# A change to a kernel

A Trainium2 kernel in Tile for eight cores. Each change is traced through the code before it is run; then its result is given, and at the end why.

## The inputs

From the reference program:

~~~python
D_MODEL = 1024
BATCH = 1
SEQ = 1024
DEPTH = 1
GRID_W = 64
CTX_LEN = 256
N_MIXERS = 4
EPS = 1e-6
N_MOD = 6
FNET_GROUPS = 4
FNET_GROUP_DIM = D_MODEL // FNET_GROUPS
NA_HEADS = 16
NA_HEAD_DIM = D_MODEL // NA_HEADS
NA_WIN_ROWS = 8
NA_WIN_COLS = 16
SG_CHUNK = 128
SG_GROUPS = 4
SG_DIM = D_MODEL
SG_GROUP_DIM = SG_DIM // SG_GROUPS
ATT_HEADS = 16
ATT_KV_HEADS = 4
ATT_GROUP = ATT_HEADS // ATT_KV_HEADS
ATT_HEAD_DIM = D_MODEL // ATT_HEADS
ATT_Q_BLOCK = 128
ROPE_THETA = 10000.0
FFN_DIM = 2816
FFN_CONV = 3
kernel_name = "hybrid_interleaved_diffusion_trunk"
_drawn_inputs = setup_float32
def setup_float32(seed: int = 0) -> dict:
    key = jax.random.key(0)
    ks = iter(jax.random.split(key, 32))
    D = D_MODEL
    inv = D ** -0.5
    n_a, n_b, n_c, n_d = (_layers_using(m) for m in range(N_MIXERS))
    qkv_dim = (ATT_HEADS + 2 * ATT_KV_HEADS) * ATT_HEAD_DIM
    return {
        "x": _normal(next(ks), (BATCH, SEQ, D), 1.0),
        "c": _normal(next(ks), (BATCH, D), 1.0),
        "ctx": _normal(next(ks), (BATCH, CTX_LEN, D), 1.0),
        "c_ctx": _normal(next(ks), (D,), 1.0),
        "w_mod": _normal(next(ks), (DEPTH, D, N_MOD * D), 0.5 * inv),
        "b_mod": _normal(next(ks), (DEPTH, N_MOD * D), 0.01),
        "g_norm_mix": 1.0 + _normal(next(ks), (DEPTH, D), 0.02),
        "g_norm_ffn": 1.0 + _normal(next(ks), (DEPTH, D), 0.02),
        "w_ffn_up": _normal(next(ks), (DEPTH, D, 2 * FFN_DIM), inv),
        "w_ffn_conv": _normal(next(ks), (DEPTH, FFN_CONV, FFN_DIM), FFN_CONV ** -0.5),
        "b_ffn_conv": _normal(next(ks), (DEPTH, FFN_DIM), 0.01),
        "w_ffn_down": _normal(next(ks), (DEPTH, FFN_DIM, D), FFN_DIM ** -0.5),
        "w_fnet_out": _normal(next(ks), (n_a, D, D), inv),
        "w_na_qkv": _normal(next(ks), (n_b, D, 3 * D), inv),
        "na_rel_bias": _normal(next(ks), (n_b, NA_HEADS, 2 * NA_WIN_ROWS - 1, 2 * NA_WIN_COLS - 1), 0.1),
        "w_na_out": _normal(next(ks), (n_b, D, D), inv),
        "w_sg_in": _normal(next(ks), (n_c, D, 2 * SG_DIM), inv),
        "g_sg_v": 1.0 + _normal(next(ks), (n_c, SG_DIM), 0.02),
        "w_sg_spatial": _normal(next(ks), (n_c, SG_GROUPS, SG_CHUNK, SG_CHUNK), SG_CHUNK ** -0.5),
        "b_sg_spatial": 1.0 + _normal(next(ks), (n_c, SG_GROUPS, SG_CHUNK), 0.01),
        "w_sg_out": _normal(next(ks), (n_c, SG_DIM, D), SG_DIM ** -0.5),
        "w_att_qkv": _normal(next(ks), (n_d, D, qkv_dim), inv),
        "g_att_q": 1.0 + _normal(next(ks), (n_d, ATT_HEAD_DIM), 0.02),
        "g_att_k": 1.0 + _normal(next(ks), (n_d, ATT_HEAD_DIM), 0.02),
        "w_att_out": _normal(next(ks), (n_d, ATT_HEADS * ATT_HEAD_DIM, D), (ATT_HEADS * ATT_HEAD_DIM) ** -0.5),
        "g_final": 1.0 + _normal(next(ks), (D,), 0.02),
    }
def setup_float32(seed=0):
    import zlib
    import numpy as np
    out = dict(_drawn_inputs(seed))
    spreads = {}
    factors = {'b_mod': 5.031, 'g_norm_mix': 8.0, 'g_norm_ffn': 8.0, 'b_ffn_conv': 47.9, 'g_final': 8.168}
    for name, (base, spread) in spreads.items():
        noise = np.random.default_rng([zlib.crc32(name.encode()), seed]).standard_normal(out[name].shape)
        drawn = base * np.exp(spread * noise) if base else spread * noise
        out[name] = jnp.asarray(drawn.astype(out[name].dtype))
    for name, factor in factors.items():
        out[name] = (out[name] * factor).astype(out[name].dtype)
    return out
def setup_inputs():
    return {k: jnp.asarray(v).astype(jnp.bfloat16) for k, v in setup_float32(0).items()}
~~~

## The kernel

This version passes the check below.

~~~python
import numpy as np
import ml_dtypes
from concourse import mybir
import concourse.bass as bass
BF = mybir.dt.bfloat16
F32 = mybir.dt.float32
ACT = mybir.ActivationFunctionType
ALU = mybir.AluOpType
ENG = mybir.EngineType
EPS = 1e-6
L = 1024
D = 1024
FF = 2816
FC = FF // 8
MT = (128, 128, 96)
def input_shard_spec():
    eight = ("core_a", "core_b", "hbm")
    return {
        "x": (None, None, eight),
        "g_norm_mix": (None, None),
        "w_ffn_conv": (None, None, eight),
        "b_ffn_conv": (None, eight),
        "w_ffn_down": (None, None, ("core_b", "hbm")),
        "g_final": (("core_b", "hbm"),),
    }
def _trig(l, k):
    th = 2 * np.pi * ((l[..., None].astype(np.int64) * k) % L) / L
    return np.cos(th) / 32.0, np.sin(th) / 32.0
def _seq_odd():
    p = np.arange(128)[:, None]
    l = np.concatenate([2 * p + q for q in range(2)], axis=1)
    c, s = _trig(l, 2 * np.arange(256) + 1)
    return np.concatenate([c, s], axis=2).astype(ml_dtypes.bfloat16)
def _seq_even():
    p = np.arange(128)[:, None]
    l = np.concatenate([2 * p + q for q in range(2)], axis=1)
    c0, s0 = _trig(l, 4 * np.arange(129))
    c2, s2 = _trig(l, 4 * np.arange(128) + 2)
    return np.concatenate([c0, s0, c2, s2], axis=2).astype(ml_dtypes.bfloat16)
def _chan_basis():
    ch = np.arange(128)[:, None]
    j = np.arange(256)[None, :]
    th = 2 * np.pi * ((ch * j) % 256) / 256
    m = np.stack([np.cos(th), -np.sin(th)], axis=1) / 16.0
    return np.ascontiguousarray(m).astype(ml_dtypes.bfloat16)
def _misc():
    p = np.arange(128)
    return np.eye(128).astype(ml_dtypes.bfloat16)
def kernel(tc, ins, outs):
    nc = tc.nc
    out = outs[0]
    so_d = nc.inline_tensor(_seq_odd(), name="seq_odd")
    se_d = nc.inline_tensor(_seq_even(), name="seq_even")
    chan_d = nc.inline_tensor(_chan_basis(), name="chan_basis")
    misc_d = nc.inline_tensor(_misc(), name="misc_const")
    hrd = nc.dram_tensor("hrd", [8, 64, 256], BF)
    rg = [list(range(8))]
    mm = nc.tensor.matmul
    V, S, G, SP = nc.vector, nc.scalar, nc.gpsimd, nc.sync
    with (
        tc.sbuf_pool(name="sb", bufs=1) as sb,
        tc.psum_pool(name="pa", bufs=6) as pa,
        tc.psum_pool(name="pb", bufs=2) as pbk,
        tc.manual_schedule(),
    ):
        def bank(name, dt=F32):
            return pa.tile([128, 512 if dt == F32 else 1024], dt, name=name, tag="a")
        def ybank(name, dt=F32):
            return pbk.tile([128, 512 if dt == F32 else 1024], dt, name=name, tag="b")
        def tile(shape, dt, name):
            return sb.tile(shape, dt, name=name)
        def after(insts, *deps):
            for inst in insts if isinstance(insts, list) else [insts]:
                for d in deps:
                    tc.add_manual_dep(
                        inst.ins, d.ins.name,
                        mybir.DependencyInfo(mybir.DependencyClass.Sync, mybir.DependencyReason.DATA),
                        reason="pace")
            return insts
        xs = sb.tile([128, 8, 128], BF, name="xs", tag="x8")
        cv = tile([128, 8], BF, "cv")
        sodd = tile([128, 2, 512], BF, "sodd")
        seven = tile([128, 2, 514], BF, "seven")
        chanb = tile([128, 2, 2, 256], BF, "chanb")
        ident = tile([128, 128], BF, "ident")
        wma = tile([128, 8, 256], BF, "wma")
        wmb = tile([128, 1, 1024], BF, "wmb")
        wms = tile([128, 8, 256], BF, "wms")
        wmc = tile([128, 1, 1024], BF, "wmc")
        csp = tile([128, 1], BF, "csp")
        vecs = tile([64, 128], BF, "vecs")
        wout = sb.tile([128, 4, 8, 256], BF, name="wout", tag="w16")
        wu = tile([128, 8, 2, FC], BF, "wu")
        wd = tile([128, 22, 256], BF, "wd")
        cvw = tile([4, FC], BF, "cvw")
        gfb = tile([128, 256], BF, "gfb")
        ssum = tile([128, 8], F32, "ssum")
        ssall = tile([128, 8, 8], F32, "ssall")
        mao = tile([128, 2], F32, "mao")
        maa = tile([128, 8, 2], F32, "maa")
        MN = (8, 2, 8)
        mbo = [tile([128, n], F32, f"mbo{i}") for i, n in enumerate(MN)]
        mba = [tile([128, 8, n], F32, f"mba{i}") for i, n in enumerate(MN)]
        xr = tile([128, 8, 128], BF, "xr")
        pq = tile([128, 2, 1024], BF, "pq")
        pqr = tile([128, 8, 2, 128], BF, "pqr")
        hd = tile([128, 8, 128], BF, "hd")
        aT = tile([128, 4, 8, 2, 128], BF, "aT")
        hrow = tile([64, 2, 1024], BF, "hrow")
        hres = tile([128, 4, 256], BF, "hres")
        gt2s = tile([128, 2, 128], BF, "gt2s")
        mCx = tile([128, 2, 32, 4], BF, "mCx")
        gt2q = tile([128, 256], BF, "gt2q")
        mTa = [tile([128, 8, 4, 128], BF, f"mTa{m}") for m in range(2)]
        mTb = tile([128, 4, 6, 128], BF, "mTb")
        fins = [tile([128, 1, 8, 129], F32, f"fin{c}") for c in range(3)] + [tile([128, 2, 8, 64], F32, "fin3")]
        sal = tile([128, 8, 2], F32, "sal")
        xin = ins["x"][0].rearrange("(b p q) c -> p b q c", b=4, q=2)
        wmr = ins["w_mod"][0].rearrange("(p k) c -> p k c", k=8)
        pidg = G.partition_id()
        for h in range(2):
            SP.dma_start(out=xs[:, 4 * h:4 * h + 4], in_=xin[:, 2 * h:2 * h + 2])
        SP.dma_start(out=ident[:], in_=misc_d[:, :])
        SP.dma_start(out=cv[:], in_=ins["c"][0].rearrange("(p k) -> p k", k=8))
        SP.dma_start(out=vecs[56:64], in_=ins["g_norm_ffn"][0].rearrange("(n p) -> n p", p=128))
        wma_src = wmr[:, :, bass.ds(pidg * 256, 256)]
        for h in range(2):
            G.dma_start(out=wma[:, 4 * h:4 * h + 4], in_=wma_src[:, 4 * h:4 * h + 4])
        pid = SP.partition_id()
        sgn = tile([128, 2, 256], BF, "sgn")
        ones = tile([128, 128], BF, "ones")
        gpad = tile([128, 3, 1026], BF, "gpad")
        tmp = tile([128, 1], F32, "tmp")
        V.memset(ones[:], 1.0)
        V.memset(tmp[:], 0.0)
        epsc = tile([128, 1], F32, "epsc")
        V.memset(epsc[:], EPS)
        V.memset(gpad[:, :, 0:1026:1025], 0.0)
        def warm(n):
            w = ybank("warm")
            for _ in range(n):
                mm(w[:, 0:128], ones[:], ones[:], start=True, stop=True)
        shared = [ssall[:], maa[:], mba[0][:], mba[1][:], mba[2][:], xr[:], pqr[:], aT[:], hrd[:, :, :], gt2q[:]]
        shared += [mTa[0][:], mTa[1][:], mTb[:]] + [f[:] for f in fins] + [sal[:]]
        with tc.collective(replica_groups=rg, shared_outs=shared, sems=30) as cc:
            sems = iter(cc.sems)
            def bcast(dst, src, acquire, **kw):
                s = next(sems)
                inc = cc.remote_dma_broadcast_einops(dst, src, remote_sem=s, **kw)
                cc.wait_inc(s, inc, acquire=[acquire])
            S.activation(tmp[:], tmp[:], ACT.Silu)
            S.dma_start(out=vecs[0:48], in_=ins["b_mod"][0].rearrange("(n p) -> n p", p=128))
            S.dma_start(out=vecs[48:56], in_=ins["g_norm_mix"][0].rearrange("(n p) -> n p", p=128))
            warm(24)
            cs = tile([128, 8], BF, "cs")
            junk = tile([128, 128], BF, "junk")
            junk2 = tile([128, 128], BF, "junk2")
            pidv = V.partition_id()
            st = {}
            for k in (0, 1, 4, 5):
                st[k] = V.scalar_tensor_tensor(
                    junk2[:], xs[:, k], 1.0 / D, xs[:, k], ALU.mult, ALU.mult, accum_out=ssum[:, k:k + 1])
            for k in (2, 3, 6, 7):
                st[k] = S.activation(junk[:], xs[:, k], ACT.Square, scale=D ** -0.5, accum_out=ssum[:, k:k + 1])
            S.activation(cs[:], cv[:], ACT.Silu)
            S.activation(tmp[:], epsc[:], ACT.Abs_reciprocal_sqrt)
            after(SP.dma_start(out=sodd[:], in_=so_d[:, :, :]), st[5])
            SP.dma_start(out=seven[:], in_=se_d[:, :, :])
            SP.dma_start(out=chanb[:, 0], in_=chan_d[:, :, :])
            bcast(ssall[:], ssum[:], ssall[:], repeat="R p f -> S p R f")
            bcast(xr[:], xs[:], xr[:], rearrange="R p S c -> S p R c")
            warm(25)
            map_ = bank("map")
            for j in range(2):
                for k in range(8):
                    mm(map_[:, j:j + 1], wma[:, k, 128 * j:128 * (j + 1)], cs[:, k:k + 1],
                       start=(k == 0), stop=(k == 7))
            vps_ = bank("vecp", BF)
            nc.tensor.transpose(vps_[:, 0:64], vecs[:], ident[0:64, 0:64])
            V.tensor_copy(csp[:], cs[:, bass.ds(pidv, 1)])
            sstot = tile([128, 8], F32, "sstot")
            V.tensor_reduce(sstot[:], ssall[:].rearrange("p r k -> p k r"), mybir.AxisListType.X, ALU.add)
            rs1 = tile([128, 8], F32, "rs1")
            S.activation(rs1[:], sstot[:], ACT.Abs_reciprocal_sqrt, bias=epsc[:])
            maoi = S.activation(mao[:], map_[:, 0:2], ACT.Copy)
            vcol = tile([128, 64], F32, "vcol")
            S.activation(vcol[:], vps_[:, 0:64], ACT.Copy)
            bcast(maa[:], mao[:], maa[:], repeat="R p f -> S p R f")
            def load_wmb():
                return SP.dma_start(out=wmb[:], in_=wmr[:, bass.ds(pid, 1), 2048:3072])
            def load_wms():
                return SP.dma_start(out=wms[:], in_=wmr[:, :, bass.ds(pid * 256 + 3072, 256)])
            def load_wmc():
                return SP.dma_start(out=wmc[:], in_=wmr[:, bass.ds(pid, 1), 5120:6144])
            wor = ins["w_fnet_out"][0].rearrange("(k p) (b c) -> p b k c", p=128, b=4)
            wur = ins["w_ffn_up"][0].rearrange("(k p) c -> p k c", p=128)
            def load_wout(b, h):
                return SP.dma_start(out=wout[:, b, 4 * h:4 * h + 4], in_=wor[:, b, 4 * h:4 * h + 4])
            def load_wout2(b, j):
                return SP.dma_start(out=wout[:, b, j:j + 2], in_=wor[:, b, j:j + 2])
            def load_wu(k, w):
                return SP.dma_start(
                    out=wu[:, k:k + 2, w], in_=wur[:, k:k + 2, bass.ds(pid * FC + FF * w, FC)])
            after(load_wout(0, 0), maoi)
            load_wmb()
            SP.dma_start(out=cvw[0:3], in_=ins["w_ffn_conv"][0])
            SP.dma_start(out=cvw[3:4], in_=ins["b_ffn_conv"][:, :])
            dpre = tile([128, 4], F32, "dpre")
            G.tensor_scalar(dpre[:, 0:1], vcol[:, bass.ds(pidg + 8, 1)], 1.0, None, ALU.add)
            G.tensor_copy(dpre[:, 1:2], vcol[:, bass.ds(pidg + 48, 1)])
            G.tensor_scalar(dpre[:, 2:3], vcol[:, bass.ds(pidg + 48, 1)], -1.0, None, ALU.mult)
            G.tensor_copy(dpre[:, 3:4], vcol[:, bass.ds(pidg, 1)])
            xn = tile([128, 8, 128], BF, "xn")
            for q in range(4, 6):
                S.activation(xn[:, q], xs[:, q], ACT.Copy, scale=rs1[:, q:q + 1])
            V.tensor_tensor(
                xn[:, 0:4], xs[:, 0:4], rs1[:, 0:4].unsqueeze(2).to_broadcast([128, 4, 128]), ALU.mult)
            for q in range(6, 8):
                V.tensor_scalar(xn[:, q], xs[:, q], rs1[:, q:q + 1], None, ALU.mult)
            G.memset(sgn[:, :, 0:256:2], 1.0)
            G.memset(sgn[:, :, 1:256:2], -1.0)
            G.tensor_tensor(chanb[:, 1], chanb[:, 0], sgn[:], ALU.mult)
            xo = tile([128, 4, 128], BF, "xo")
            xe = tile([128, 4, 128], BF, "xe")
            xee = tile([128, 2, 128], BF, "xee")
            xeo = tile([128, 2, 128], BF, "xeo")
            xoi = V.tensor_tensor(xo[:], xn[:, 0:4], xn[:, 4:8], ALU.subtract)
            V.tensor_tensor(xe[:], xn[:, 0:4], xn[:, 4:8], ALU.add)
            V.tensor_tensor(xee[:], xe[:, 0:2], xe[:, 2:4], ALU.add)
            V.tensor_tensor(xeo[:], xe[:, 0:2], xe[:, 2:4], ALU.subtract)
            po_c, po_s, pe_c, pe_s = bank("po_c"), bank("po_s"), bank("pe_c"), bank("pe_s")
            nxo = tile([128, 2, 128], BF, "nxo")
            S.activation(nxo[:], xo[:, 2:4], ACT.Copy, scale=-1.0)
            def odd0(dst, c0):
                for q in range(2):
                    mm(dst[:, 0:256], xo[:, q], sodd[:, q, c0:c0 + 256], start=(q == 0), stop=False)
            def odd1(dst, c1, r, other, stop):
                for q in range(2):
                    mm(dst[:, r:256:2], other[:, q], sodd[:, q, c1 + r:c1 + 256:2], start=False,
                       stop=(stop and q == 1))
            odd0(po_c, 0)
            odd0(po_s, 256)
            odd1(po_s, 0, 0, xo[:, 2:4], False)
            odd1(po_c, 256, 1, xo[:, 2:4], False)
            odd1(po_c, 256, 0, nxo, True)
            odd1(po_s, 0, 1, nxo, True)
            dcol = tile([128, 3], F32, "dcol")
            maf = maa[:].rearrange("p r j -> p (r j)")
            for i in range(2):
                V.scalar_tensor_tensor(
                    dcol[:, i:i + 1], maf[:, bass.ds(pidv + 8, 1)], dpre[:, 0:1], dpre[:, i + 1:i + 2], ALU.add, ALU.mult)
            V.tensor_scalar(dcol[:, 2:3], maf[:, bass.ds(pidv, 1)], dpre[:, 3:4], 32.0, ALU.add, ALU.mult)
            for dst, src, a, b in (
                (pe_c[:, 0:257:2], xee, 0, 129), (pe_c[:, 1:257:2], xeo, 258, 386),
                (pe_s[:, 0:257:2], xee, 129, 258), (pe_s[:, 1:257:2], xeo, 386, 514),
            ):
                for q in range(2):
                    mm(dst, src[:, q], seven[:, q, a:b], start=(q == 0), stop=(q == 1))
            dp, dn = dcol[:, 0:1], dcol[:, 1:2]
            P, Q = pq[:, 0], pq[:, 1]
            Pv = P.rearrange("c (b q p) -> c q b p", b=4, q=2)
            Qv = Q.rearrange("c (b q p) -> c q b p", b=4, q=2)
            def two(ap):
                return ap.rearrange("c (b p) -> c b p", b=2)
            def rev(ps, hi):
                return two(ps[:, hi:hi - 256:-1] if hi >= 256 else ps[:, hi::-1])
            S.activation(Pv[:, 1, 0:2], two(po_c[:, 0:256]), ACT.Copy, scale=dp)
            S.activation(Pv[:, 1, 2:4], rev(po_c, 255), ACT.Copy, scale=dp)
            S.activation(Pv[:, 0, 0:2], two(pe_c[:, 0:256]), ACT.Copy, scale=dp)
            S.activation(Pv[:, 0, 2:4], rev(pe_c, 256), ACT.Copy, scale=dp)
            ev1 = S.activation(P[:, 0:1], pe_c[:, 0:1], ACT.Identity, scale=dp, bias=dcol[:, 2:3])
            V.tensor_scalar(Qv[:, 1, 0:2], two(po_s[:, 0:256]), dp, None, ALU.mult)
            V.tensor_scalar(Qv[:, 1, 2:4], rev(po_s, 255), dn, None, ALU.mult)
            V.tensor_scalar(Qv[:, 0, 0:2], two(pe_s[:, 0:256]), dp, None, ALU.mult)
            ev2 = V.tensor_scalar(Qv[:, 0, 2:4], rev(pe_s, 256), dn, None, ALU.mult)
            bcast(pqr[:], pq[:].rearrange("p q (s t) -> p q s t", s=8), pqr[:], rearrange="R p q S t -> S p R q t")
            load_wout2(0, 4)
            load_wout2(0, 6)
            load_wout(1, 0)
            def mods(i):
                w, nj = (wmb, wms, wmc)[i], MN[i]
                mbp = ybank("mbp")
                for j in range(nj):
                    nk = w.shape[1]
                    for k in range(nk):
                        mm(mbp[:, j:j + 1], w[:, k, 128 * j:128 * (j + 1)], csp[:] if nk == 1 else cs[:, k:k + 1],
                           start=(k == 0), stop=(k == nk - 1))
                mi = S.activation(mbo[i][:], mbp[:, 0:nj], ACT.Copy)
                bcast(mba[i][:], mbo[i][:], mba[i][:], repeat="R p f -> S p R f")
                return mi
            def mod_cols(i, c0, n, dt=F32):
                mB = tile([128, n], dt, f"mB{i}")
                if i == 1:
                    src = mba[i][:].rearrange("p r j -> p (r j)")
                else:
                    red = tile([128, n], F32, f"red{i}")
                    V.tensor_reduce(red[:], mba[i][:].rearrange("p r j -> p j r"), mybir.AxisListType.X, ALU.add)
                    src = red[:]
                V.tensor_tensor(mB[:], src, vcol[:, c0:c0 + n], ALU.add)
                return mB
            xtp = bank("xtp", BF)
            for k in range(8):
                nc.tensor.transpose(xtp[:, 128 * k:128 * (k + 1)], xr[:, k], ident[:])
            mods(0)
            warm(20)
            after(load_wout(1, 1), ev1, ev2)
            for b in range(2, 4):
                for h in range(2):
                    load_wout(b, h)
            load_wms()
            load_wmc()
            load_wu(0, 0)
            cw = tile([128, 3, 4], F32, "cw")
            cp = bank("cp")
            for m, n in enumerate(MT):
                mm(cp[0:n, 4 * m:4 * m + 4], cvw[:, 128 * m:128 * m + n], ident[0:4, 0:4],
                   start=True, stop=True)
            xT = tile([128, 1024], BF, "xT")
            V.tensor_copy(xT[:], xtp[:])
            V.tensor_copy(cw[:, 0:2].rearrange("p m j -> p (m j)"), cp[:, 0:8])
            V.tensor_copy(cw[0:96, 2], cp[0:96, 8:12])
            warm(3)
            fT = tile([128, 8, 128], BF, "fT")
            for h in range(4):
                if h == 2:
                    mA = mod_cols(0, 16, 8)
                fp = bank("fp")
                for jj in range(2):
                    j = 2 * h + jj
                    n = 0
                    for i in range(2):
                        for s in range(2):
                            mm(fp[:, 128 * jj:128 * (jj + 1)], chanb[:, i, s, 128 * jj:128 * (jj + 1)],
                               pqr[:, 2 * h + i, s], start=(n == 0), stop=(n == 3))
                            n += 1
                fo = fT[:, 2 * h:2 * h + 2].rearrange("p a b -> p (a b)")
                if h % 2 == 0:
                    S.activation(fo, fp[:, 0:256], ACT.Copy)
                else:
                    V.tensor_copy(fo, fp[:, 0:256])
            hT = tile([128, 8, 128], BF, "hT")
            hsq = tile([128, 8, 128], BF, "hsq")
            kb = {(w, m, hh): None for (w, m) in ((0, 0), (0, 1), (0, 2)) for hh in range(2)}
            aTv = aT[:].rearrange("c g (b q) o p -> c g o b p q", q=2)
            def up(ps, w, m, n, k, hh):
                mm(ps[0:n, :], wu[:, k, w, 128 * m:128 * m + n],
                   aTv[:, k // 2, k % 2, 2 * hh:2 * hh + 2], start=(k == 0), stop=(k == 7))
            def kstep(k):
                for i, (w, m, hh) in enumerate(kb):
                    if i == 3:
                        aux(k)
                    if kb[w, m, hh] is None:
                        kb[w, m, hh] = bank("kb")
                    up(kb[w, m, hh], w, m, MT[m], k, hh)
            hn = tile([128, 8, 128], BF, "hn")
            rsc = tile([128, 1], BF, "rsc")
            hTs = []
            def ymm(yp, o, a, b):
                for j in range(a, b):
                    mm(yp[:, 0:128], wout[:, o // 2, j, 128 * (o % 2):128 * (o % 2) + 128], fT[:, j],
                       start=(j == 0), stop=(j == 7))
            for o0, cutj in ((0, 6), (2, 8), (4, 8), (6, 8)):
                yps2 = [(bank if o0 % 4 else ybank)("yp") for _ in range(2)]
                if cutj < 8:
                    for i in range(2):
                        ymm(yps2[i], o0 + i, 0, cutj)
                for i in range(2):
                    o, yp = o0 + i, yps2[i]
                    ymm(yp, o, cutj % 8, 8)
                    hTs.append(
                        V.scalar_tensor_tensor(
                            hT[:, o], yp[:, 0:128], mA[:, o:o + 1], xT[:, 128 * o:128 * (o + 1)], ALU.mult, ALU.add))
                    S.activation(hsq[:, o], hT[:, o], ACT.Square, scale=D ** -0.5)
            warm(4)
            after(load_wu(2, 0), mods(1))
            msp = bank("msp")
            for o in range(8):
                mm(msp[:, 0:1], hsq[:, o], ones[:, 0:1], start=(o == 0), stop=(o == 7))
            S.activation(rsc[:], msp[:, 0:1], ACT.Abs_reciprocal_sqrt, bias=epsc[:])
            warm(7)
            rsb = ybank("rsb")
            mm(rsb[:, 0:128], rsc[:].to_broadcast([128, 128]), ident[:], start=True, stop=True)
            warm(4)
            def row(j):
                htp = bank("htp", BF)
                for o in range(8):
                    nc.tensor.transpose(htp[0:64, 128 * o:128 * (o + 1)], hT[:, o, j::2], ident[:])
                S.activation(hrow[:, j], htp[0:64], ACT.Copy)
            for o0, n in ((0, 1), (1, 1), (2, 2), (4, 2), (6, 2)):
                s2 = slice(o0, o0 + n)
                if o0 == 0:
                    mS = mod_cols(1, 24, 16)
                V.tensor_tensor(
                    hn[:, s2], hT[:, s2], rsb[:, 0:128].unsqueeze(1).to_broadcast([128, n, 128]), ALU.mult)
                if o0 == 0:
                    d2 = tile([128, 8], F32, "d2")
                    V.scalar_tensor_tensor(d2[:], mS[:, 8:16], 1.0, vcol[:, 56:64], ALU.add, ALU.mult)
                for o in range(o0, o0 + n):
                    hd_ = V.tensor_scalar(
                        hd[:, o], hn[:, o], d2[:, o:o + 1], mS[:, o:o + 1], ALU.mult, ALU.add)
                if o0 == 1:
                    row(0)
                if o0 == 2:
                    after(load_wu(4, 0), hd_)
                    load_wu(6, 0)
                    wdr = ins["w_ffn_down"][0].rearrange("(r x) f -> x r f", r=8)
                    for m in (1, 0):
                        for r in (0, 4):
                            SP.dma_start(
                                out=wd[:, 8 * m + r:8 * m + r + 4], in_=wdr[128 * m:128 * (m + 1), r:r + 4])
                    for k in (0, 2, 4, 6):
                        load_wu(k, 1)
                    mC = mod_cols(2, 40, 8, BF)
                    V.tensor_copy(
                        mCx[:], mC[:].rearrange("p (u n) -> p n u", n=2).unsqueeze(2).to_broadcast([128, 2, 32, 4]))
                dst = aT[:, o0 // 2, :, o0 % 2:o0 % 2 + n]
                bcast(dst, hd[:, s2], dst, repeat="R p o t -> S p R o t")
                if o0 == 0:
                    mods(2)
            row(1)
            for r in range(8):
                SP.dma_start(
                    out=wd[16 * r:16 * (r + 1), 16:22],
                    in_=wdr[256:352, r].rearrange("(i s) f -> s i f", s=16))
            SP.dma_start(out=gfb[:], in_=ins["g_final"][:].unsqueeze(0).to_broadcast([128, 256]))
            def aux(k):
                if k == 0:
                    S.activation(tmp[:], tmp[:], ACT.Silu)
                if k == 1:
                    gp = ybank("gp")
                    for n in range(2):
                        mm(gp[:, 128 * n:128 * (n + 1)], mCx[:, n].rearrange("p t u -> p (t u)"), ident[:],
                           start=True, stop=True)
                    S.activation(gt2s[:].rearrange("p n f -> p (n f)"), gp[:, 0:256], ACT.Copy)
                    bcast(gt2q[:], gt2s[:].rearrange("p n f -> p (n f)"), gt2q[:],
                          rearrange="R (t S) f -> S (R t) f", sizes={"t": 16})
                if k == 7:
                    bcast(hrd[:, :, :], hrow[:].rearrange("p j (u f) -> p (j u) f", u=4), hrd[:, :, :],
                          rearrange="R k S f -> S R k f")
                    for r in range(8):
                        h, b, q = r // 4, r // 2 % 2, r % 2
                        SP.dma_start(
                            out=hres[64 * q + 32 * b:64 * q + 32 * b + 32, 2 * h:2 * h + 2],
                            in_=hrd[r].rearrange("(t e) f -> t e f", e=2))
            warm(9)
            for k in range(8):
                kstep(k)
            def wd_scale(eng, a, b):
                eng.tensor_tensor(
                    wd[:, a:b], wd[:, a:b], gt2q[:].unsqueeze(1).to_broadcast([128, b - a, 256]), ALU.mult)
            wd_scale(V, 0, 8)
            wd_scale(G, 8, 16)
            wd_scale(G, 16, 22)
            mTd = sb.tile([128, 2, 8, 4, 128], BF, name="mTd", tag="w16")
            mTe = tile([96, 8, 4, 128], BF, "mTe")
            mds = [mTd[:, 0], mTd[:, 1], mTe[:]]
            sgs = {}
            def g_evict(m, n, ps):
                for hh in range(2):
                    S.activation(gpad[0:n, m, 1 + 512 * hh:513 + 512 * hh], ps[hh][0:n, :], ACT.Copy)
            cs3 = {}
            hs = [slice(512 * h, 512 * (h + 1)) for h in range(2)]
            def tap2(m, h):
                n = MT[m]
                cs3[m, h] = [sb.tile([128, 512], BF, name=f"c{j}", tag=f"c{j}", bufs=3) for j in range(3)]
                S.activation(
                    cs3[m, h][2][0:n], gpad[0:n, m, 512 * h + 2:512 * h + 514], ACT.Copy, scale=cw[0:n, m, 2:3])
            def tap01(m, h, eng, steps=(0, 1, 2)):
                n = MT[m]
                c = cs3[m, h]
                o = 512 * h
                for k in steps:
                    if k < 2:
                        eng.tensor_scalar(c[k][0:n], gpad[0:n, m, o + k:o + k + 512], cw[0:n, m, k:k + 1], None, ALU.mult)
                    else:
                        eng.tensor_tensor(c[1][0:n], c[0][0:n], c[1][0:n], ALU.add)
            def taps(m, h):
                n = MT[m]
                c = cs3[m, h]
                V.tensor_tensor(c[2][0:n], c[2][0:n], c[1][0:n], ALU.add)
            def silu(m, h):
                n = MT[m]
                sgs[m, h] = sb.tile([128, 512], BF, name="sg", tag="sg", bufs=6)
                S.activation(sgs[m, h][0:n], cs3[m, h][2][0:n], ACT.Silu, bias=cw[0:n, m, 3:4])
            def gate(m, h, ps, a=0, b=4):
                n = MT[m]
                def v(ap):
                    return ap.rearrange("p (k g q) -> p g q k", g=4, q=2)
                return V.tensor_tensor(
                    mds[m][:, 4 * h + a:4 * h + b, 0].rearrange("p g (q k) -> p g q k", q=2),
                    v(ps[0:n, :])[:, a:b], v(sgs[m, h][0:n])[:, a:b], ALU.mult)
            def dup(m, a, b):
                n = MT[m]
                return V.tensor_copy(
                    mds[m][:, a:b, 1:4], mds[m][:, a:b, 0:1].to_broadcast([n, b - a, 3, 128]))
            def up_inner(m, h, bk):
                ps = bk("ui")
                for k in range(8):
                    up(ps, 1, m, MT[m], k, h)
                return ps
            def ship(m, h):
                dup(m, 4 * h, 4 * h + 4)
                dst = mTa[m][:, :, 2 * h:2 * h + 2]
                bcast(dst, mds[m].rearrange("p (c j) u t -> p c (j u) t", j=2)[:, 2 * h:2 * h + 2], dst,
                      rearrange="R p c S t -> S p R c t")
            def ship2(c):
                d = dup(2, 2 * c, 2 * c + 2)
                bcast(mTb[:, c], mTe[:, 2 * c:2 * c + 2].rearrange("p j u t -> p (j u) t"), mTb[:, c],
                      rearrange="R (i s) S t -> S (R s) i t", sizes={"s": 16})
                return d
            yps = {}
            def cols(c, a):
                n = 256 if c < 3 else 128
                return n, slice(n * a, n * (a + 1))
            def down01(c, a, bk):
                n, f = cols(c, a)
                yps[c, a] = bk("yps")
                for m in range(2):
                    for r in range(8):
                        mm(yps[c, a][:, 0:n], mTa[m][:, r, c], wd[:, 8 * m + r, f], start=(m == 0 and r == 0), stop=False)
            def down2(c, a):
                n, f = cols(c, a)
                for i in range(6):
                    mm(yps[c, a][:, 0:n], mTb[:, c, i], wd[:, 16 + i, f], start=False, stop=(i == 5))
            junk3 = tile([128, 256], BF, "junk3")
            def emit(c, a=0):
                n, f = cols(c, a)
                zt = tile([128, n // 2 + 1], F32, f"zt{c}{a}")
                z = tile([128, n], BF, f"z{c}{a}")
                V.tensor_tensor(z[:], yps[c, a][:, 0:n], hres[:, c, f], ALU.add)
                V.tensor_tensor(zt[:, 0:n // 2].bitcast(BF), z[:], gfb[:, f], ALU.mult)
                acc, w = (zt[:, n // 2:n // 2 + 1], n // 2 + 1) if c < 3 else (sst[:, a:a + 1], n // 2)
                sq = S.activation(junk3[:, 0:n], z[:], ACT.Square, scale=D ** -0.5, accum_out=acc)
                if a == 1:
                    bcast(sal[:], sst[:], sal[:], repeat="R p f -> S p R f")
                bcast(fins[c][:, a], zt[:, 0:w], fins[c][:, a], repeat="R p f -> S p R f")
                return sq
            sst = tile([128, 2], F32, "sst")
            outr = out[0].rearrange("(h k e j q) f -> h e q k j f", h=2, e=2, j=2, q=2)
            sss, ots = {}, {}
            def factor(c):
                ss = sss[c] = tile([128, 2], F32, f"ss{c}")
                if c < 3:
                    V.tensor_reduce(
                        ss[:], fins[c][:, 0, :, 128].rearrange("p (j u) -> p j u", j=2), mybir.AxisListType.X, ALU.add)
                else:
                    V.tensor_reduce(
                        ss[:], sal[:].rearrange("p (j u) a -> p j (u a)", j=2), mybir.AxisListType.X, ALU.add)
                S.activation(ss[:], ss[:], ACT.Abs_reciprocal_sqrt, bias=epsc[:])
                ots[c] = sb.tile([128, 2, 1024], BF, name="ot", tag="ot", bufs=3)
            def scale(c, j):
                w = 1 if c < 3 else 2
                n = 256 // w
                V.tensor_scalar(
                    ots[c][:, j].rearrange("p (u w f) -> p w u f", u=4, w=w),
                    fins[c][:, :, 4 * j:4 * j + 4, 0:n // 2].bitcast(BF),
                    sss[c][:, j:j + 1], None, ALU.mult)
            def store(c, j, engs):
                o = outr[c // 2, c % 2]
                return [e.dma_start(out=o[q, :, j], in_=ots[c][64 * q:64 * (q + 1), j]) for q, e in enumerate(engs)]
            g_evict(0, 128, [kb[0, 0, 0], kb[0, 0, 1]])
            tap2(0, 0)
            tap01(0, 0, V)
            g_evict(1, 128, [kb[0, 1, 0], kb[0, 1, 1]])
            taps(0, 0)
            tap2(1, 0)
            tap01(1, 0, V)
            silu(0, 0)
            taps(1, 0)
            g_evict(2, 96, [kb[0, 2, 0], kb[0, 2, 1]])
            vs = {}
            vs[0, 0] = up_inner(0, 0, ybank)
            gate(0, 0, vs[0, 0])
            ship(0, 0)
            tap2(2, 0)
            tap01(2, 0, V)
            silu(1, 0)
            taps(2, 0)
            vs[1, 0] = up_inner(1, 0, ybank)
            tap2(2, 1)
            tap01(2, 1, G, (0,))
            gate(1, 0, vs[1, 0])
            ship(1, 0)
            tap01(2, 1, G, (1,))
            silu(2, 0)
            tap2(0, 1)
            tap2(1, 1)
            vs[2, 0] = up_inner(2, 0, bank)
            gate(2, 0, vs[2, 0])
            ship2(0)
            ship2(1)
            tap01(2, 1, G, (2,))
            vs[0, 1] = up_inner(0, 1, bank)
            tap01(0, 1, V)
            taps(0, 1)
            silu(0, 1)
            tap01(1, 1, V)
            taps(1, 1)
            silu(1, 1)
            taps(2, 1)
            down01(0, 0, bank)
            down2(0, 0)
            emit(0)
            gate(0, 1, vs[0, 1])
            ship(0, 1)
            silu(2, 1)
            S.activation(tmp[:], epsc[:], ACT.Abs_reciprocal_sqrt)
            vs[1, 1] = up_inner(1, 1, bank)
            gate(1, 1, vs[1, 1])
            ship(1, 1)
            down01(1, 0, ybank)
            down2(1, 0)
            factor(0)
            for j in range(2):
                scale(0, j)
                st0 = store(0, j, (SP, SP))
            vs[2, 1] = up_inner(2, 1, bank)
            emit(1)
            after(st0, gate(2, 1, vs[2, 1], 0, 2))
            ship2(2)
            gate(2, 1, vs[2, 1], 2, 4)
            factor(1)
            ship2(3)
            down01(2, 0, bank)
            down2(2, 0)
            for j in range(2):
                scale(1, j)
                st1 = store(1, j, (SP, SP))
            after(st1[0], emit(2))
            for a in range(2):
                down01(3, a, bank)
                down2(3, a)
            emit(3, 0)
            after(st1[1], emit(3, 1))
            factor(2)
            for j in range(2):
                scale(2, j)
                store(2, j, (SP, G))
            factor(3)
            for j in range(2):
                scale(3, j)
                store(3, j, (SP, G))
~~~

## The check

Each version is built for the chip and then run in the instruction-level simulator with its race detector on. The run must end, and the outputs must be finite and agree with the reference within bounds. A version can fail by a data race, a semaphore race, a deadlock, NaN or inf, wrong values, a read of memory that it has not written, or a refusal by the build. The simulator fills memory that was never written with NaN and refuses most reads of bytes that still belong to an earlier tile. Tile gives a tile its slot at its first write; tiles of one tag take their slots in the order in which the code first writes them, while other ready work may be reordered; a deadlock over slots is found when the kernel is built.

## Change 1, to the kernel above

~~~diff
--- before.py
+++ after.py
@@ -120,12 +120,11 @@
         pidg = G.partition_id()
         for h in range(2):
             SP.dma_start(out=xs[:, 4 * h:4 * h + 4], in_=xin[:, 2 * h:2 * h + 2])
+        SP.dma_start(out=cv[:], in_=ins["c"][0].rearrange("(p k) -> p k", k=8))
         SP.dma_start(out=ident[:], in_=misc_d[:, :])
-        SP.dma_start(out=cv[:], in_=ins["c"][0].rearrange("(p k) -> p k", k=8))
         SP.dma_start(out=vecs[56:64], in_=ins["g_norm_ffn"][0].rearrange("(n p) -> n p", p=128))
         wma_src = wmr[:, :, bass.ds(pidg * 256, 256)]
-        for h in range(2):
-            G.dma_start(out=wma[:, 4 * h:4 * h + 4], in_=wma_src[:, 4 * h:4 * h + 4])
+        G.dma_start(out=wma[:, 0:6], in_=wma_src[:, 0:6])
         pid = SP.partition_id()
         sgn = tile([128, 2, 256], BF, "sgn")
         ones = tile([128, 128], BF, "ones")
@@ -157,10 +156,10 @@
             junk2 = tile([128, 128], BF, "junk2")
             pidv = V.partition_id()
             st = {}
-            for k in (0, 1, 4, 5):
+            for k in (0, 1, 4, 5, 6):
                 st[k] = V.scalar_tensor_tensor(
                     junk2[:], xs[:, k], 1.0 / D, xs[:, k], ALU.mult, ALU.mult, accum_out=ssum[:, k:k + 1])
-            for k in (2, 3, 6, 7):
+            for k in (2, 3, 7):
                 st[k] = S.activation(junk[:], xs[:, k], ACT.Square, scale=D ** -0.5, accum_out=ssum[:, k:k + 1])
             S.activation(cs[:], cv[:], ACT.Silu)
             S.activation(tmp[:], epsc[:], ACT.Abs_reciprocal_sqrt)
@@ -168,6 +167,7 @@
             SP.dma_start(out=seven[:], in_=se_d[:, :, :])
             SP.dma_start(out=chanb[:, 0], in_=chan_d[:, :, :])
             bcast(ssall[:], ssum[:], ssall[:], repeat="R p f -> S p R f")
+            G.dma_start(out=wma[:, 6:8], in_=wma_src[:, 6:8])
             bcast(xr[:], xs[:], xr[:], rearrange="R p S c -> S p R c")
             warm(25)
             map_ = bank("map")
@@ -219,7 +219,6 @@
                 V.tensor_scalar(xn[:, q], xs[:, q], rs1[:, q:q + 1], None, ALU.mult)
             G.memset(sgn[:, :, 0:256:2], 1.0)
             G.memset(sgn[:, :, 1:256:2], -1.0)
-            G.tensor_tensor(chanb[:, 1], chanb[:, 0], sgn[:], ALU.mult)
             xo = tile([128, 4, 128], BF, "xo")
             xe = tile([128, 4, 128], BF, "xe")
             xee = tile([128, 2, 128], BF, "xee")
@@ -247,9 +246,10 @@
             dcol = tile([128, 3], F32, "dcol")
             maf = maa[:].rearrange("p r j -> p (r j)")
             for i in range(2):
-                V.scalar_tensor_tensor(
-                    dcol[:, i:i + 1], maf[:, bass.ds(pidv + 8, 1)], dpre[:, 0:1], dpre[:, i + 1:i + 2], ALU.add, ALU.mult)
-            V.tensor_scalar(dcol[:, 2:3], maf[:, bass.ds(pidv, 1)], dpre[:, 3:4], 32.0, ALU.add, ALU.mult)
+                G.scalar_tensor_tensor(
+                    dcol[:, i:i + 1], maf[:, bass.ds(pidg + 8, 1)], dpre[:, 0:1], dpre[:, i + 1:i + 2], ALU.add, ALU.mult)
+            G.tensor_scalar(dcol[:, 2:3], maf[:, bass.ds(pidg, 1)], dpre[:, 3:4], 32.0, ALU.add, ALU.mult)
+            G.tensor_tensor(chanb[:, 1], chanb[:, 0], sgn[:], ALU.mult)
             for dst, src, a, b in (
                 (pe_c[:, 0:257:2], xee, 0, 129), (pe_c[:, 1:257:2], xeo, 258, 386),
                 (pe_s[:, 0:257:2], xee, 129, 258), (pe_s[:, 1:257:2], xeo, 386, 514),
~~~

### Trace

1. Hunks in diff order.
   - The loads of `cv` and `ident` swap places on the SP queue.
   - The two G loads of `wma` (4 + 4 of the k blocks) become one G load of `wma[:, 0:6]`.
   - The sums of squares: V takes k = 0, 1, 4, 5, 6 and S takes k = 2, 3, 7, filling columns of `ssum`.
   - A G load of `wma[:, 6:8]` is added between the `ssall` and `xr` broadcasts.
   - The G product into `chanb[:, 1]` leaves its old place after the `sgn` memsets.
   - The three `dcol` instructions move from V to G and index with `pidg`; the `chanb[:, 1]` product follows them.
   - No pool tag, PSUM bank or explicit `cc.sems` entry changes.

2. Swap of `cv` and `ident`. Both destinations are separate bufs=1 tiles, each with one writer. `cv` is first read by `S.activation(cs[:], cv[:], ACT.Silu)`, and `ident` by the transpose of `vecs`. Both readers come later in the code, so Tile records the read after write. Nothing here relied on queue order; this closes.

3. Coverage of `wma`. The matmuls read `wma[:, k, 128 * j:128 * (j + 1)]` for k = 0..7, j = 0, 1. The first load writes k = 0..5, the second k = 6, 7. Does the second load precede the readers in the code? It stands after `bcast(ssall...)`, and `map_ = bank("map")` with its loop comes after `bcast(xr...)` and `warm(25)`. So k = 0 depends on the first DMA, k = 5 on the first, k = 6 and 7 on the second. `wma_src[:, 6:8]` has shape [128, 2, 256], equal to the destination. All 8 blocks are written.

4. Size of the first load. Each (p, k) pair of the source is a run of 256 bf16 values, 512 bytes. 128 × 6 = 768 runs over 16 engines is 48 each, against 32 for each old half. That is far from filling a 16 KiB-per-partition descriptor carveout.

5. Could the added G load stall a broadcast for ever? Suppose the broadcasts and their waits sit on G's queue; the issuing engine of `remote_dma_broadcast_einops` is not printed. The load needs only `ins["w_mod"]` and the untouched `wma` blocks; it waits on no peer. It sits after the `ssall` send, so even if `cc.wait_inc` holds the queue, every core has already sent its `ssum`. No cycle arises. The `for` list of `next(sems)` is consumed in the same order by the same broadcasts, so each remote semaphore keeps its meaning.

6. Sums of squares. V's k = 6 computes (x · 1/1024) · x summed into `ssum[:, 6:7]`; S previously computed (x/32)² summed, which is the same quantity. The eight columns: V 0, 1, 4, 5, 6; S 2, 3, 7. Each is written exactly once. `after(SP.dma_start(out=sodd[:]...), st[5])` still finds key 5, and `st` has all keys. `junk2` is rewritten on V alone and `junk` on S alone, and nothing reads either. `bcast(ssall[:], ssum[:], ...)` reads the whole tile after both engines' writes, which Tile orders.

7. `dcol` on G: values. `maf` is [128, 16]; column 2r + j holds block j of rank r. Core 0 reads columns 8 and 0, core 3 reads 11 and 3, core 7 reads 15 and 7, all in range. `pidg = G.partition_id()` is G's own value, already used by `vcol[:, bass.ds(pidg + 8, 1)]`, and it equals the index that `pidv` held on V. Iteration i = 0 gives (maf + dpre0) · dpre1 into `dcol[:, 0:1]`; i = 1 uses dpre2 into column 1; the last gives (maf + dpre3) · 32. The arithmetic is unchanged.

8. `dcol` on G: legality. `maa`, `dpre` and `dcol` are all F32 SBUF tiles, so no PSUM operand reaches GpSimd, which the Trainium skill's PSUM page forbids. The pointer scalars are [128, 1] and fp32, and all operands start at partition 0. Is `scalar_tensor_tensor` accepted on GpSimd? The Trainium skill does not say; it gives elementwise tensor work as allowed but slower there, and nothing printed refuses this form. A residual doubt remains over the build's acceptance.

9. `dcol` on G: ordering. `dpre` is written by G and read by G. The skill's GPSIMD page warns that consecutive Pool instructions do not hold the eight cores together, so a read of another core's partitions could be stale. Here each core reads its own 16 partitions, and Tile tracks the access besides. `maa` is filled by remote writes; `cc.wait_inc(s, inc, acquire=[acquire])` names `maa[:]` as acquired, and the G read comes after it in the code, in the same way that `wd_scale(G, 8, 16)` reads the broadcast `gt2q`. Readers of `dcol` are on S (`scale=dp`, `bias=dcol[:, 2:3]`) and V (`dp`, `dn`), all traced later, now crossing engines with tracked waits.

10. Moved `chanb[:, 1]`. Its inputs are `chanb[:, 0]`, loaded by SP, and `sgn`, whose memsets on G precede it. Its first reader is the `fp` loop, `mm(fp[...], chanb[:, i, s, ...])` with i = 1, far below the new position. Does delaying it behind the `maa` wait form a ring? G's `dcol` needs `maa`; `maa` needs each core's `mao`, from `map_`, from `wma` and `cs`. The `maa` broadcast is traced before `dpre`. None of those depends on `chanb[:, 1]` or on any later G instruction. The `pqr` broadcast needs `pq`, hence `dcol`, which precedes it on G. The chain is acyclic.

11. V after the removal. `dcol` left V; V's `xeo` is now followed by the `Qv` evictions, which read `po_s` and `pe_s`. The shared-tile wait for `maa` goes to G, while V obtains it through `dcol`. The only remaining V use of `pidv` is `cs[:, bass.ds(pidv, 1)]`. PSUM accesses and banks are as before, so no new bank conflict appears.

12. Weighing. No fault was found on any schedule. The riskiest new access is the G `scalar_tensor_tensor` reading `maf[:, bass.ds(pidg + 8, 1)]`: its data order is closed by `cc.wait_inc(s, inc, acquire=[acquire])` and its operands are all SBUF fp32. The only open doubt is the build's acceptance of that instruction on GpSimd. The forecast is that the version passes, with a refusal by the build as the next likeliest result.

Verdict before the run: it passes the check (chance of passing: 82 in 100).

### Result

The version was refused by the build.

~~~text
ValueError: I-322: Engine Pool is invalid for TensorScalarPtr instruction. Must be DVE. A scalar_tensor_tensor runs only on the Vector engine (DVE), and the compiler refuses the program. Use nc.vector.scalar_tensor_tensor
~~~

## Trying a fix

The build refuses a `scalar_tensor_tensor` on the Pool engine: its instruction, named TensorScalarPtr in the message, must be on DVE. The only such calls on G are the two that the change moved from V, one per pass of `for i in range(2)`, into columns 0 and 1 of `dcol`; step 8 left their acceptance open. All other `scalar_tensor_tensor` calls are on V. The repair must supply (`maf` + `dpre[:, 0:1]`) · `dpre[:, i + 1:i + 2]` on Pool. The last operand is one value per partition, so `tensor_scalar` with two pointer scalars computes it. The kernel that passed already runs `tensor_scalar` on G with one pointer scalar, in `tap01(2, 1, G, (0,))`. A return to V would undo the move.

~~~diff
--- before.py
+++ after.py
@@ -247,5 +247,5 @@
             maf = maa[:].rearrange("p r j -> p (r j)")
             for i in range(2):
-                G.scalar_tensor_tensor(
+                G.tensor_scalar(
                     dcol[:, i:i + 1], maf[:, bass.ds(pidg + 8, 1)], dpre[:, 0:1], dpre[:, i + 1:i + 2], ALU.add, ALU.mult)
             G.tensor_scalar(dcol[:, 2:3], maf[:, bass.ds(pidg, 1)], dpre[:, 3:4], 32.0, ALU.add, ALU.mult)
~~~

The two calls become `tensor_scalar`, with the same operands, order of operations and fp32 scalars, so `dcol` keeps its values and its readers keep their dependencies. No tile, slot or semaphore is added. V already runs `tensor_scalar` with two pointer scalars for `hd`; on G only one pointer scalar is shown to pass. That form on Pool, and a fault hidden behind the refusal, are the small remaining risks. Chance of passing: 88 in 100.

The patched version passed the check.

The run confirms that the build accepts `G.tensor_scalar` with two pointer scalars and that no second fault stood behind the refusal; the patched version was not run on a chip. The patch cures the fault for the check, adds no ordering and gives up no part of the change. Two `G.tensor_tensor` instructions per column, an add and then a multiply, might also serve; no run tested that form.

## Why change 1 failed

The deciding rule comes from the build: which engines may run an instruction depends on its kind, and a `scalar_tensor_tensor` runs only on the Vector engine, whatever its operands hold and in whatever order events fall. In the kernel before the change these two lines stood on V, and that engine alone protected them.

On a chip. The build refuses this version, so no program exists and nothing reaches a chip.

The trace in hindsight. Step 8 reached the right line and asked the right question, "Is `scalar_tensor_tensor` accepted on GpSimd?", then leaned on "nothing printed refuses this form", though it kept a residual doubt. That treats a missing refusal as permission. The kernel before the change gave a warning: there every `scalar_tensor_tensor` is on V, while G's compute instructions are only `tensor_scalar`, `tensor_copy`, `tensor_tensor` and `memset`. The new call was the first of its kind on G. That pattern is a hint, not a proof, but the chance of 82 was too high for it.

Step 5 supposes that `cc.wait_inc` might hold G's queue. As used here it executes nothing and holds no engine; this core's later accesses to the acquired buffer wait. The conclusion of step 5 stands. Step 5 also speaks of a "`for` list of `next(sems)`"; the code takes one `next(sems)` in each `bcast`.

To carry over. When an instruction moves from Vector to GpSimd, check that the instruction kind itself is allowed there, besides its operands: `scalar_tensor_tensor` is refused on Pool, while `tensor_scalar` with two column scalars was accepted here.
